# A change to a kernel

A Trainium2 kernel in raw Bass. Each change is traced through the code before it is run; then its result is given, and at the end why.

## The inputs

From the reference program:

~~~python
D_MODEL = 1024
BATCH = 1
SEQ = 256
DEPTH = 2
GRID_W = 64
CTX_LEN = 256
HEAD_DIM = 64
MIX_WIDTH = D_MODEL
A_HEADS = MIX_WIDTH // (2 * HEAD_DIM)
A_WIDTH = A_HEADS * HEAD_DIM
DECAY_LORA = 64
ICLR_LORA = 64
GATE_LORA = 128
B_HEADS = MIX_WIDTH // (2 * HEAD_DIM)
B_KV_HEADS = 2
WINDOW = 128
BLOCK = 128
C_HEADS = MIX_WIDTH // (2 * HEAD_DIM)
NA_KH = 8
NA_KW = 16
NA_QC = 16
NA_KC = 32
D_HEADS = MIX_WIDTH // (2 * HEAD_DIM)
D_KV_HEADS = 2
D_FF = 4 * D_MODEL
ROPE_BASE = 10000.0
NORM_EPS = 1e-6
GN_EPS = 64e-5
NEG_INF = -1e30
ATTN_SCALE = HEAD_DIM ** -0.5
N_EVEN = (DEPTH + 1) // 2
N_ODD = DEPTH // 2
A_IN = 3 * A_WIDTH + 2 * DECAY_LORA + 2 * ICLR_LORA + GATE_LORA
B_IN = (B_HEADS + 2 * B_KV_HEADS) * HEAD_DIM
C_IN = 3 * C_HEADS * HEAD_DIM
D_IN = (D_HEADS + 2 * D_KV_HEADS) * HEAD_DIM
EVEN_IN = A_IN + B_IN
ODD_IN = C_IN + D_IN
DEPTH_2 = 1
NSA_HEADS = 8
NSA_KV_GROUPS = 2
NSA_GROUP = NSA_HEADS // NSA_KV_GROUPS
NSA_HEAD_DIM = 64
ROPE_THETA = 500000.0
def setup_inputs(seed=0):
    out = dict(first_inputs(seed))
    for name, value in second_inputs(seed + 1).items():
        if name != "x":
            out[name + "_2"] = value
    return out
def setup_inputs(seed=0):
    import zlib
    import numpy as np
    out = dict(_drawn_inputs(seed))
    spreads = {}
    factors = {'a_w2': 8.0,
     'a_a0': 4.377,
     'a_gn_w': 3.195,
     'a_gn_b': 6.48,
     'b_sink': 8.0,
     'd_q_gain': 8.0,
     'd_k_gain': 8.0,
     'norm_mix_w_2': 4.207,
     'cmp_pe_k_2': 64.0,
     'cmp_pe_v_2': 64.0,
     'ret_gn_w_2': 8.0,
     'norm_ffn_w_2': 13.117,
     'ffn_conv_b_2': 26.881,
     'norm_final_w_2': 7.788,
     'c_rpb': 3.006}
    for name, (base, spread) in spreads.items():
        noise = np.random.default_rng([zlib.crc32(name.encode()), seed]).standard_normal(out[name].shape)
        drawn = base * np.exp(spread * noise) if base else spread * noise
        out[name] = jnp.asarray(drawn.astype(out[name].dtype))
    for name, factor in factors.items():
        out[name] = (out[name] * factor).astype(out[name].dtype)
    return out
~~~

## The kernel

This version passes the check below. Parts that the changes do not touch are left out, as marked.

~~~python
def program(nc, I, C, out):
    import math
    import concourse.bass as bass
    from concourse import mybir
    from contextlib import ExitStack
    F32, F32R = mybir.dt.float32, mybir.dt.float32r
    ALU = mybir.AluOpType
    ACT = mybir.ActivationFunctionType
    AX = mybir.AxisListType
    MUL, ADD, SUB, MAX = ALU.mult, ALU.add, ALU.subtract, ALU.max
    ctx = ExitStack()
    AREA = 53200
    WIN = []
    with ExitStack() as under:
        for i in range(AREA // 2048):
            WIN.append(under.enter_context(nc.sbuf_tensor(f"window{i}", [128, 2048], F32R)))
    arena = ctx.enter_context(nc.sbuf_tensor("arena", [128, AREA], F32))
    extra = ctx.enter_context(nc.sbuf_tensor("extra", [128, 3584], F32))
    banks = [ctx.enter_context(nc.psum_tensor(f"bank{i}", [128, 512], F32)) for i in range(8)]
    class Op:
        def __init__(self, fn, waits, compute):
            self.fn, self.waits, self.compute, self.marked, self.value = fn, waits, compute, False, 0
    class Queue:
        def __init__(self, name, chain):
            self.name, self.chain, self.ops, self.tail, self.owed = name, chain, [], None, []
            self.sem = ctx.enter_context(nc.semaphore("s_" + name))
        def add(self, fn, after=(), compute=True, place=None):
            waits = [t for t in after if t is not None]
            if place is None:
                waits += self.owed
                self.owed = []
            for t in waits:
                if t[0] != "dma":
                    t[1].marked = True
            op = Op(fn, waits, compute)
            if place is None:
                self.ops.append(op)
            else:
                self.ops.insert(self.ops.index(place) + 1, op)
            if compute and (place is None or place is self.tail):
                self.tail = op
            return (self, op)
        def last(self):
            return None if self.tail is None else (self, self.tail)
    PE, VE, SC, GP, SP = Queue("pe", False), Queue("ve", True), Queue("sc", True), Queue("gp", True), Queue("sp", False)
    ENG = [PE, VE, SC, GP]
    def done():
        return [q.last() for q in ENG if q.last() is not None]
    def barrier():
        t = done()
        for q in ENG:
            q.owed = [x for x in t if x[0] is not q] + q.owed
    n_sem = [0]
    def new_sem():
        n_sem[0] += 1
        return ctx.enter_context(nc.semaphore(f"s_d{n_sem[0]}"))
    def load(q, pairs, after=()):
        s = new_sem()
        for i, (dst, src) in enumerate(pairs):
            q.add(lambda e, dst=dst, src=src: e.dma_start(dst, src).then_inc(s, 16) and None,
                  after if i == 0 else (), compute=False)
        return ("dma", s, 16 * len(pairs))
    top = [0]
    def sb(*shape):
        n = 1
        for x in shape:
            n *= x
        a = arena[:, top[0]:top[0] + n]
        top[0] += n
        assert top[0] <= AREA, top[0]
        if len(shape) == 2:
            a = a.rearrange("p (a b) -> p a b", a=shape[0])
        elif len(shape) == 3:
            a = a.rearrange("p (a b c) -> p a b c", a=shape[0], b=shape[1])
        return a
    def sb_aligned(*shape):
        top[0] = (top[0] + 2047) // 2048 * 2048
        return sb(*shape)
    def rr(a, dt=None):
        c = a.offset % AREA
        span = sum((n - 1) * step for step, n in list(a.ap)[1:])
        assert c // 2048 == (c + span) // 2048 < len(WIN), (c, span)
        w = WIN[c // 2048][:, :]
        if dt is not None:
            w = w.bitcast(dt)
        ap = [list(x) for x in a.ap]
        ap[0][0] = w.ap[0][0]
        return bass.AP(tensor=w.tensor, offset=(a.offset // AREA) * 2048 + c % 2048, ap=ap)
    class Pair:
        def __init__(self, hi, lo):
            self.hi, self.lo = hi, lo
    idle = [(b, ()) for b in banks]
    def take():
        assert idle, "no bank"
        return idle.pop(0)
    def give(b, *t):
        idle.append((b, t))
    def mm(o, l, r, start=True, stop=True, after=(), skip=False):
        return PE.add(lambda e: e.matmul(o, l, r, start=start, stop=stop, skip_group_check=skip), after)
    def tr(o, i, idn, after=()):
        return PE.add(lambda e: e.transpose(o, i, idn), after)
    def act(o, i, f, after=(), **k):
        return SC.add(lambda e: e.activation(o, i, f, **k), after)
    def tt(o, a, b, op, after=(), q=VE):
        return q.add(lambda e: e.tensor_tensor(o, a, b, op), after)
    def ts(o, a, s1, s2, op0, op1=None, after=(), q=VE):
        if op1 is None:
            return q.add(lambda e: e.tensor_scalar(o, a, s1, None, op0), after)
        return q.add(lambda e: e.tensor_scalar(o, a, s1, s2, op0, op1), after)
    def stt(o, a, s, b, op0, op1, after=(), q=VE):
        return q.add(lambda e: e.scalar_tensor_tensor(out=o, in0=a, scalar=s, in1=b, op0=op0, op1=op1), after)
    def cp(o, i, after=(), q=VE):
        if q is SC:
            return act(o, i, ACT.Copy, after)
        return q.add(lambda e: e.tensor_copy(o, i), after)
    def recip(o, i, after=()):
        return VE.add(lambda e: e.reciprocal(o, i), after)
    def rmax(o, i, after=()):
        return VE.add(lambda e: e.tensor_reduce(o, i, AX.X, MAX), after)
    def zero(o, after=(), q=GP, v=0.0):
        return q.add(lambda e: e.memset(o, v), after)
    flip = [0]
    def ev(o, i, after=()):
        flip[0] ^= 1
        return cp(o, i, after, SC if flip[0] else VE)
    def split(raw, hi, lo, after, q=None):
        t = act(rr(hi), raw, ACT.Copy, after)
        return tt(rr(lo), raw, rr(hi, F32), SUB, [t], q=q or VE)
    xt_at = top[0]
    XT, XH = sb(8, 512), sb(8, 512)
    X = Pair(XH, XT)
    NSLOT = 4
    RING = [sb(2048) for _ in range(NSLOT)]
    ring_top = top[0]
    HIGH = [sb(2048) for _ in range(3)]
    high_top = top[0]
    h_at = top[0]
    H = sb(4, 1024)
    gb_at = top[0]
    GB = sb(2, 1024)
    VC = sb(512)
    MOD = [sb(48, 2), sb(48, 2)]
    DER = sb(8, 8, 2)
    SSQ = sb(4, 4)
    RS = sb(4, 4)
    DIAG = extra[:, 2048:2560].rearrange("p (a b) -> p a b", a=4)
    SV = sb(8, 32)
# ... lines 148 to 151 left out
    bones = sb(128)
    JUNK = extra[:, 2560:3584]
# ... lines 154 to 158 left out
    class Slot:
        pass
    def wload(parts):
        s = live[ring_at[0] % len(live)]
        ring_at[0] += 1
        for i, (dst, src) in enumerate(parts(RING[s])):
            SP.add(lambda e, dst=dst, src=src, s=s: e.dma_start(dst, src).then_inc(ring_sem[s], 16) and None,
                   ring_free[s] if i == 0 else (), compute=False)
            ring_n[s] += 16
        w = Slot()
        w.i, w.ap, w.tok, w.high = s, RING[s], ("dma", ring_sem[s], ring_n[s]), None
        return w
    def wfree(w, t):
        ring_free[w.i] = (t,)
        if w.high is not None:
            high_free[w.high] = (t,)
    high_free, high_at = [()] * 3, [0]
    early = [None]
    def part_ways(w, n):
        i = high_at[0] % 3
        high_at[0] += 1
        raw, hi = w.ap[:, 0:n], HIGH[i][:, 0:n]
        sc, ve = early[0] or (None, None)
        t = SC.add(lambda e: e.activation(rr(hi), raw, ACT.Copy), [w.tok, *high_free[i]], place=sc)
        t = VE.add(lambda e: e.tensor_tensor(rr(raw), raw, rr(hi, F32), SUB), [t], place=ve)
        early[0] = (SC.ops[-1], VE.ops[-1])
        w.high, w.tok = i, t
        return hi
    def cols(W, c0, n, k0=0, nk=8, whole=False):
        src = W[k0 * 128:(k0 + nk) * 128, c0:c0 + n].rearrange("(k p) f -> p k f", p=128)
        w = wload(lambda r: [(r[:, 0:nk * n].rearrange("p (k f) -> p k f", k=nk), src)])
        w.v = w.ap[:, 0:nk * n].rearrange("p (k f) -> p k f", k=nk)
        if whole:
            early[0] = (SC.ops[-1], VE.ops[-1]) if VE.ops else None
        else:
            w.v = Pair(part_ways(w, nk * n).rearrange("p (k f) -> p k f", k=nk), w.v)
        w.nk = nk
        return w
    def cols_of(W, pieces, nk=8):
        tot = sum(n for _, n in pieces)
        def parts(r):
            v = r[:, 0:nk * tot].rearrange("p (k f) -> p k f", k=nk)
            at, res = 0, []
            for c0, n in pieces:
                res.append((v[:, :, at:at + n], W[0:nk * 128, c0:c0 + n].rearrange("(k p) f -> p k f", p=128)))
                at += n
            return res
# ... lines 206 to 210 left out
    def mm3(o, l, r, start, stop, after=()):
        mm(o, rr(l[0]), rr(r[0]), start, False, after)
        mm(o, rr(l[0]), rr(r[1]), False, False)
        return mm(o, rr(l[1]), rr(r[0]), False, stop)
    def fm(w, f0, x, n, after=()):
        b, free = take()
        for k in range(w.nk):
            t = mm3(b[:, 0:n], [a[:, k, f0:f0 + 128] for a in (w.v.hi, w.v.lo)], [a[:, k, 0:n] for a in (x.hi, x.lo)],
                    k == 0, k == w.nk - 1, [w.tok, *free, *after] if k == 0 else ())
        return b, t
    def tm(w, f0, nf, x, tok, after=()):
        b, free = take()
        s = slice(tok * 128, tok * 128 + 128)
        for k in range(w.nk):
            t = mm3(b[:, 0:nf], [a[:, k, s] for a in (x.hi, x.lo)], [a[:, k, f0:f0 + nf] for a in (w.v.hi, w.v.lo)],
                    k == 0, k == w.nk - 1, [w.tok, *free, *after] if k == 0 else ())
        return b, t
    def by_tokens(w, f0, x, ntok, tmp):
        b, t = fm(w, f0, x, ntok * 128)
        t = cp(tmp[:, 0:ntok * 128], b[:, 0:ntok * 128], [t], SC)
        give(b, t)
        b, free = take()
        for k in range(ntok):
            t = tr(b[:, k * 128:k * 128 + 128], tmp[:, k * 128:k * 128 + 128], ident, [t, *free] if k == 0 else ())
        return b, t
    t_id = load(SP, [(ident, C["ident"])])
    def load_h(after=()):
        return load(SC, [(H[:, 0:2, :], I["x"][0].rearrange("(t p) d -> p t d", p=128)),
                         (H[:, 2:4, :], I["ctx"][0].rearrange("(t p) d -> p t d", p=128))], after)
    mark = top[0]
    VR = [sb(128) for _ in range(4)]
    place, row, pairs = {}, 0, []
    def vec(name, ap):
        nonlocal row
        n = ap.shape[0]
        place[name] = (row, n)
        done_ = 0
        while done_ < n:
            m = min(n - done_, 128 - row % 128)
            pairs.append((VR[row // 128][row % 128:row % 128 + m, :], ap[done_:done_ + m, :]))
            row += m
            done_ += m
    def rows(ap):
        return ap.rearrange("(n q) -> n q", q=128)
# ... lines 255 to 284 left out
    b, free = take()
    t = tr(b[:, 0:16], VR[0][0:16, :], ident[0:16, 0:16], [t_v0, t_id, *free])
    t0 = cp(VC[:, 0:16], b[:, 0:16], [t])
    give(b, t0)
    def col(name, j=0, n=1):
        r = place[name][0]
        return VC[:, r + j:r + j + n]
    act(SV[:, :, 0], col("c", 0, 8), ACT.Silu, [t0, zero(SV, q=VE)])
    t_sv = act(SV[:, :, 1], col("c_ctx", 0, 8), ACT.Silu)
    b, free = take()
# ... lines 295 to 299 left out
    t_vc = t
    def modulation(i, f0=0, f1=24):
        last = None
        for s in range(f0, f1):
            w = cols(I["w_ada"][i], s * 256, 256, whole=True)
            b, free = take()
            for k in range(8):
                q = 32 * (k % 4)
                t = mm(b[q:q + 32, 0:256], SV[:, k, :], w.v[:, k, :], k < 4, k >= 4, [w.tok, t_sv, *free] if k == 0 else ())
            wfree(w, t)
            r = arow[s % 2]
            t = cp(r, b[:, 0:256], [t, arow_free[s % 2]], SC)
            give(b, t)
            if last is not None:
                turn_row(i, *last)
            last = s, t
            yield
        turn_row(i, *last)
    def turn_row(i, s, t):
        r = arow[s % 2]
        b, free = take()
        for f in range(2):
            t = mm(b[:, 2 * f:2 * f + 2], r[:, f * 128:f * 128 + 128], sel, after=[t, t_id, *free])
        arow_free[s % 2] = t
        bias = col("b_ada" + str(i), 2 * s, 2).unsqueeze(2).to_broadcast([128, 2, 2])
        t = tt(MOD[i][:, 2 * s:2 * s + 2, :], b[:, 0:4].rearrange("p (a s) -> p a s", s=2), bias, ADD, [t])
        give(b, t)
    def run(*gens):
        gens = list(gens)
        while gens:
            for g in list(gens):
                if next(g, done) is done:
                    gens.remove(g)
    def staggered_(gens):
        going, gens = [], list(gens)
        while gens or going:
            if gens:
                going.append(gens.pop(0))
            for g in list(going):
                if next(g, done) is done:
                    going.remove(g)
            yield
    def staggered(gens):
        run(staggered_(gens))
    def by(n, g):
        for i, x in enumerate(g):
            if i % n == n - 1:
                yield x
    gain_made = []
    def gains(i, g, part, d):
        gain_made[:] = [stt(DER[:, d, :, :], MOD[i][:, part * 8:part * 8 + 8, :], 1.0,
                            col(g + str(i), 0, 8).unsqueeze(2).to_broadcast([128, 8, 2]), ADD, MUL)]
    def spread(vecs, dst, after=()):
        for half in range(2):
            b, free = take()
            for j in range(4):
                t = mm(b[:, j * 128:j * 128 + 128], vecs(half * 4 + j).to_broadcast([128, 128]), ident,
                       after=[*after, *free] if j == 0 else ())
            t = ev(dst[:, half * 512:half * 512 + 512], b[:, :], [t])
            give(b, t)
        return t
    def gate_cols(i, g, part):
        d = 4 + 2 * i + (part == 5)
        return d, tt(DER[:, d, :, :], MOD[i][:, part * 8:part * 8 + 8, :],
                     col(g + str(i), 0, 8).unsqueeze(2).to_broadcast([128, 8, 2]), MUL)
    def gate_rows(dt, streams, after):
        d, t = dt
        for s in range(streams):
            spread(lambda k: DER[:, d, k, s:s + 1], GB[:, s, :], [t, *after])
    def rstd_of(x, n, eps, k, junk, after=()):
        a, b_ = tiny[:, 4 * k:4 * k + 1], tiny[:, 4 * k + 1:4 * k + 2]
        t = act(junk, x, ACT.Square, after, accum_out=a)
        t = ts(b_, a, 1.0 / n, eps, MUL, ADD, [t])
        t = act(b_, b_, ACT.Sqrt, [t])
        return recip(tiny[:, 4 * k + 2:4 * k + 3], b_, [t]), tiny[:, 4 * k + 2:4 * k + 3]
    def turn(src, ntok, dst, gain=None, shift=None, after=(), nf=8):
        for k in range(ntok):
            for q in range(0, nf, 4):
                b, free = take()
                for j in range(4):
                    t = tr(b[:, j * 128:j * 128 + 128], src[:, k, (q + j) * 128:(q + j) * 128 + 128], ident,
                           [*after, *free] if j == 0 else ())
                hi, lo = [a[:, q:q + 4, k * 128:k * 128 + 128] for a in (dst.hi, dst.lo)]
                if gain is None:
                    tv = split(b[:, :].rearrange("p (a c) -> p a c", a=4), hi, lo, [t])
                    give(b, tv)
                    continue
                for j in range(4):
                    o, i = dst.lo[:, q + j, k * 128:k * 128 + 128], b[:, j * 128:j * 128 + 128]
                    s = 0 if k < 2 else 1
                    g = gain(q + j, s)
                    if q:
                        t1 = act(o, i, ACT.Identity, [t], scale=g, bias=shift(q + j, s) if shift else 0.0)
                    elif shift:
                        t1 = ts(o, i, g, shift(q + j, s), MUL, ADD, [t])
                    else:
                        t1 = ts(o, i, g, None, MUL, None, [t])
                give(b, t1)
                split(lo, hi, lo, [t1])
        return [SC.last(), VE.last()]
    def normed(k, gain, shift, before=None, after=()):
        t = before(k) if before else None
        yield
        t = act(JUNK, H[:, k, :], ACT.Square, [t, *after], accum_out=RS[:, k, 0:1])
        yield
        t = ts(RS[:, k, 1:2], RS[:, k, 0:1], 1.0 / 1024, 1e-6, MUL, ADD, [t])
        t = act(RS[:, k, 1:2], RS[:, k, 1:2], ACT.Sqrt, [t])
        t = recip(RS[:, k, 2:3], RS[:, k, 1:2], [t])
        t = ts(DIAG[:, k, :], ident, RS[:, k, 2:3], None, MUL, None, after)
        yield
        s, made = 0 if k < 2 else 1, []
        for q in (0, 4):
            b, free = take()
            for j in range(4):
                tp = mm(b[:, j * 128:j * 128 + 128], H[:, k, (q + j) * 128:(q + j) * 128 + 128], DIAG[:, k, :],
                        after=[t, *free] if j == 0 else ())
            for j in range(4):
                o, i, g = X.lo[:, q + j, k * 128:k * 128 + 128], b[:, j * 128:j * 128 + 128], gain(q + j, s)
                if q:
                    t1 = act(o, i, ACT.Identity, [tp, *after, *gain_made], scale=g, bias=shift(q + j, s) if shift else 0.0)
                elif shift:
                    t1 = ts(o, i, g, shift(q + j, s), MUL, ADD, [tp, *after])
                else:
                    t1 = ts(o, i, g, None, MUL, None, [tp, *after])
            give(b, t1)
            made.append(t1)
        yield
        parts = [[a[:, q:q + 4, k * 128:k * 128 + 128] for a in (X.lo, X.hi)] for q in (0, 4)]
        th = [act(rr(hi), lo, ACT.Copy, [t]) for (lo, hi), t in zip(parts, made)]
        yield
        for (lo, hi), t in zip(parts, th):
            tt(rr(lo), lo, rr(hi, F32), SUB, [t])
        yield
    def norm_turn(ntok, gain, shift, before=None, after=()):
        staggered(normed(k, gain, shift, before, after) for k in range(ntok))
        return [VE.last()]
    def residual(O, after=()):
        def add(k):
            t = VE.add(lambda e: e.tensor_reduce(RS[:, k, 0:1], SSQ[:, k, :], AX.X, ADD), [SC.last()])
            t = ts(RS[:, k, 1:2], RS[:, k, 0:1], 1.0 / 1024, 1e-6, MUL, ADD, [t])
            t = act(RS[:, k, 1:2], RS[:, k, 1:2], ACT.Sqrt, [t])
            t = recip(RS[:, k, 2:3], RS[:, k, 1:2], [t])
            return stt(H[:, k, :], O[:, k, :], RS[:, k, 2:3], H[:, k, :], MUL, ADD, after)
        return add
    def out_proj(parts, x, ntok, O, after, ready=None, add=False, gate=False, then=()):
        going = []
        for c in range(4):
            bs = [take() for _ in range(ntok)]
            at, tot = 0, sum(p[2] for p in parts)
            for W, k0, nk in parts:
                w = cols(W, c * 256, 256, k0, nk)
                end = c == 3 and at + nk == tot
                steps = [(k, m) for m in range(ntok) for k in range(nk)] if end else [(k, m) for k in range(nk) for m in range(ntok)]
                for k, m_ in steps:
                    b, free = bs[m_]
                    s, i = slice(m_ * 128, m_ * 128 + 128), at + k
                    dep = [w.tok, *free, *after] if k == 0 else []
                    t = mm3(b[:, 0:256], [a[:, i, s] for a in (x.hi, x.lo)], [a[:, k, :] for a in (w.v.hi, w.v.lo)],
                            i == 0, i == tot - 1, dep + (ready[i] if ready and c == 0 else []))
                    if end and k == nk - 1:
                        out_block(O, c, m_, b, t, add, gate)
                        if then:
                            going.append(then[m_])
                            going = [g for g in going if next(g, done) is not done]
                at += nk
                wfree(w, t)
            if c < 3:
                for m_ in range(ntok):
                    out_block(O, c, m_, bs[m_][0], t, add, gate)
        run(*going)
    def out_block(O, c, m_, b, t, add, gate):
        s = slice(c * 256, c * 256 + 256)
        o, i, r = O[:, m_, s], b[:, 0:256], GB[:, m_ // 2, s]
# ... lines 473 to 485 left out
    def ffn(i, ntok, xr, gain, shift):
        n = ntok * 128
        nt = 8192 // n
        h1 = Pair(sb_aligned(nt, n), sb_aligned(nt, n))
        O = sb(ntok, 1024)
        W = I["w_ff2"][i]
        gate = gate_cols(i, "g_post_ff", 5)
        for part in range(32 // nt):
            ready, later = [], []
            was = done() if part else xr
            for j in range(nt):
                if j % 2 == 0:
                    w = cols(I["w_ff1"][i], (part * nt + j) * 128, 256)
                b, t = fm(w, (j % 2) * 128, X, n, xr if j == 0 else ())
                if j % 2:
                    wfree(w, t)
                raw, hi = h1.lo[:, j, :], h1.hi[:, j, :]
                if n == 512 or j % 2:
                    t1 = act(raw, b[:, 0:n], ACT.Relu, [t, *was])
                    give(b, t1)
                    t1 = tt(raw, raw, raw, MUL, [t1], q=GP if n == 256 else VE)
                else:
                    t1 = act(raw, b[:, 0:n], ACT.Relu, [t, *was])
                    give(b, t1)
                    t1 = tt(raw, raw, raw, MUL, [t1])
                later.append((raw, hi, raw, [t1]))
                if len(later) > 2:
                    ready.append([split(*later.pop(0))])
                if part == 0 and j == 3:
                    gate_rows(gate, ntok // 2, [VE.last()])
            ready += [[split(*x)] for x in later]
            parts = [(W, part * nt + k, 8) for k in range(0, nt, 8)]
            end = part == 32 // nt - 1
            x_read = [PE.last()]
            out_proj(parts, h1, ntok, O, (), ready, part > 0, end,
                     [normed(k, gain, shift, residual(O), x_read) for k in range(ntok)] if end else ())
        return [VE.last()]
    def attend(items, after):
        NP, NT = 4, 3
        P = [GB.rearrange("p a b -> p (a b)")[:, i * 512:i * 512 + 512] for i in range(NP)]
        PT = [extra[:, i * 512:i * 512 + 512] for i in range(NT)]
        st = sb(NP, 8)
        p_free, pt_free = [()] * NP, [()] * NT
        ready, obank = {}, [None]
        def first(i):
            it = items[i]
# ... lines 532 to 539 left out
            if it.get("sink") is not None:
                t = ts(s[:, 1:2], s[:, 0:1], it["sink"], -1.0, MAX, MUL)
            else:
                t = ts(s[:, 1:2], s[:, 0:1], -1.0, None, MUL)
# ... lines 544 to 561 left out
        def second(i):
            it = items[i]
            b, free = take()
            for x, (c0, kw, _) in enumerate(it["kts"]):
                t = tr(b[0:kw, x * 128:x * 128 + 128], P[i % NP][:, c0:c0 + kw], ident,
                       [ready[i], *free] if x == 0 else ())
            p_free[i % NP] = (t,)
            nk = len(it["kts"])
            kw = max(k for _, k, _ in it["kts"])
            t = act(PT[i % NT][0:kw, 0:nk * 128], b[0:kw, 0:nk * 128], ACT.Copy, [t, *pt_free[i % NT], *(after if i < NT else ())])
            give(b, t)
            ready[i] = t
# ... lines 574 to 597 left out
    def rotate(x, n, R, cos, sin, tmp, after, outs=None):
        b, free = take()
        t = mm(b[:, 0:n], R, x, after=[*after, *free])
        t1 = tt(tmp, b[:, 0:n], sin, MUL, [t])
        give(b, t1)
        tt(x, x, cos, MUL)
        for i, o in enumerate(outs or ()):
            s = slice(64 * i, 64 * i + 64)
            t = tt(o[s], x[s], tmp[s], ADD)
        return t if outs else tt(x, x, tmp, ADD)
    def head_sums(x, sq, n, after, scale=None):
        k = {} if scale is None else {"scale": scale}
        t = act(sq, x, ACT.Square, after, **k)
        b, free = take()
        t = mm(b[:, 0:n], bones, sq, after=[t, *free])
        return b, t
    stores = []
    at_x = lambda i: (lambda f, s: DER[:, i, f, s:s + 1], lambda f, s: MOD[i][:, f, s:s + 1])
    tiles = [normed(k, *at_x(0), after=[t_h]) for k in range(4)]
    for n in range(3):
        for g in tiles:
            next(g)
    run(modulation(0, 0, 8))
    top[0] = mark
    gains(0, "g_pre_mix", 1, 0)
    staggered(tiles)
    xr = [VE.last()]
    m_layer = top[0]
    OT = sb_aligned(8, 512)
    m_out = top[0]
    pA = sb(15, 512)
    m_b = top[0]
    qB, qZ = sb(4, 256), sb(8, 512)
    kB = sb(2, 512)
    vB = sb(4, 128)
    PT0 = GB[:, 0, 0:512]
# ... lines 634 to 637 left out
    t_c = load(SC, [(Rx, C["Rax"]), (cosx, C["cosax"]), (sinx, C["sinax"]), (wmask, C["wmask"]),
                    (snk[0:1, :], I["b_sink"])], done())
    tt(mu0, col("a_mu_prev", 0, 15), col("a_mu_next", 0, 15), ADD)
    ts(mu0, mu0, -1.0, 1.0, MUL, ADD)
    W = I["w_in_even"][0]
    xb = xr
    def a_proj():
        for j in range(15):
            if j % 2 == 0:
                w = cols(W, j * 128, min(256, 1920 - j * 128))
            b, t = fm(w, (j % 2) * 128, X, 512)
            if j % 2 or j == 14:
                wfree(w, t)
            o = pA[:, j, :].rearrange("p (s t) -> p s t", s=2)
            i = b[:, :].rearrange("p (s t) -> p s t", s=2)
            t = act(pA[:, j, :], b[:, :], ACT.Identity, [t], scale=mu0[:, j:j + 1])
            stt(o[:, :, 1:256], i[:, :, 0:255], col("a_mu_prev", j), o[:, :, 1:256], MUL, ADD, [t])
            t = stt(o[:, :, 0:255], i[:, :, 1:256], col("a_mu_next", j), o[:, :, 0:255], MUL, ADD)
            give(b, t)
            yield
        act(pA[:, 12, :], pA[:, 12, :], ACT.Tanh, [t])
        act(pA[:, 14, :], pA[:, 14, :], ACT.Sigmoid)
# ... lines 660 to 673 left out
        t1 = ev(kB[:, g, :], b[:, :], [t])
# ... lines 675 to 679 left out
    t1 = ev(vB, b[:, :].rearrange("p (k f) -> p k f", k=4), [t])
    give(b, t1)
    b, free = take()
# ... lines 683 to 689 left out
    tmp = sb(256)
    def b_rotate():
        t = [t_c, *done()]
        for j in range(4):
            rotate(qB[:, j, :], 256, Rx, cosx, sinx, tmp, t, [qZ[:, 2 * j + i, 0:256] for i in range(2)])
            yield
        for g in range(2):
            rotate(kB[:, g, 0:256], 256, Rx, cosx, sinx, tmp, t)
            yield
        yield from by(3, attend(items, [VE.last()]))
    items = []
    for pair in range(4):
        for h in (2 * pair, 2 * pair + 1):
            po, g = 64 * (h % 2), h // 4
            for qt in range(2):
                q = qZ[:, h, qt * 128:qt * 128 + 128]
                items.append(dict(
                    n=512, mms=[(q, kB[:, g, 0:512], 0, 512), (ident, wmask[:, qt, :], 0, 256)],
                    sink=snkb[:, h:h + 1], po=po, oc=qt * 128, begin=True, end=True,
                    kts=[(k * 128, 128, vB[:, k, g * 64:g * 64 + 64]) for k in range(4)],
                    open=h % 2 == 0 and qt == 0, close=OT[:, 4 + pair, 0:256] if h % 2 and qt else None))
        for h in (2 * pair, 2 * pair + 1):
            po, g = 64 * (h % 2), h // 4
            for qt in range(2):
                q = qZ[:, h, 256 + qt * 128:256 + qt * 128 + 128]
                items.append(dict(
                    n=256, mms=[(q, kB[:, g, 256:512], 0, 256)],
                    sink=snkb[:, h:h + 1], po=po, oc=qt * 128, begin=True, end=True,
                    kts=[(k * 128, 128, vB[:, 2 + k, g * 64:g * 64 + 64]) for k in range(2)],
                    open=h % 2 == 0 and qt == 0, close=OT[:, 4 + pair, 256:512] if h % 2 and qt else None))
    run(a_proj(), b_rotate())
    barrier()
    top[0] = m_b
    CH0 = math.exp(-0.5)
    NCH = 4
    del live[1:]
    spare = [(xt_at, xt_at + 8192), (ring_top - 6144, high_top), (h_at, h_at + 4096), (gb_at, gb_at + 2048)]
    def sp(*shape):
        n = 1
        for x in shape:
            n *= x
        for i, (a0, a1) in enumerate(spare):
            if a1 - a0 >= n:
                spare[i] = (a0 + n, a1)
                keep, top[0] = top[0], a0
                r = sb(*shape)
                top[0] = keep
                return r
        return sb(*shape)
    wide = [extra[:, i * 1024:i * 1024 + 1024] for i in range(3)]
    AR = [[sp(2, 512) for _ in range(2)], [a.rearrange("p (a b) -> p a b", a=2) for a in wide[0:2]]]
    BE = [[sp(512) for _ in range(2)], [wide[2][:, 0:512], wide[2][:, 512:1024]]]
    KA = [[sp(512) for _ in range(2)] for _ in range(2)]
    ET, FF, RT = [[sp(8, 128) for _ in range(2)] for _ in range(3)]
    VB = [sp(8, 128) for _ in range(2)]
    kb, sg, cu, ex, kk = [sp(512) for _ in range(5)]
    w2s, a2s, g2s, scanm = [sp(512) for _ in range(4)]
    tri, lvl = sp(2, 2, 128), sp(2, 6, 64)
    PC = sp(2, 8)
    Zb = extra[:, 3072:3584].rearrange("p (a b c) -> p a b c", a=2, b=2)
    ka1 = sp(4)
# ... lines 751 to 760 left out
        z.free = [zero(z.Q)]
# ... lines 762 to 767 left out
    HV = [(0, 64), (64, 128)]
    def product(l, r, after):
        b, free = take()
        l, r = (x if isinstance(x, list) else [x] for x in (l, r))
        for c in range(NCH):
            for i in range(len(l)):
                t = mm(b[:, c * 128:c * 128 + 128], l[i](c), r[i](c), i == 0, i == len(l) - 1,
                       [*after, *free] if c == 0 and i == 0 else ())
        return b, t
    def turned(src, dst, after):
        b, free = take()
        for c in range(3):
            mm(b[:, c * 128:c * 128 + 128], src[:, c * 64:c * 64 + 128], ident, after=[*after, *free] if c == 0 else ())
        mm(b[0:64, 384:512], src[:, 192:256], ident)
        t = mm(b[64:128, 384:512], src[:, 0:64], ident)
        cp(dst[0:64, :, 0:64], v4(b)[0:64, :, 0:64], [t], SC)
        cp(dst[64:128, 1:4, 64:128], v4(b)[64:128, 0:3, 64:128], (), SC)
        t = cp(dst[64:128, 0, 64:128], v4(b)[64:128, 3, 64:128], (), SC)
        give(b, t)
        return t
    at_ = lambda m: (lambda c: m[:, c, :])
    def unit(z, p, d, half, prepared):
        ar, be, ka, Vbd, PN = AR[p % 2], BE[p % 2], KA[p % 2], VB[p % 2], PNs[p]
        c0 = half * NCH
# ... lines 792 to 801 left out
        b2, t2 = product(at_(z.Q), at_(arv), dep)
# ... lines 803 to 805 left out
        t2 = cp(two(z.MK), twice(v4(b2)[:, :, 64:128]), (), SC)
# ... lines 807 to 812 left out
        b, free = take()
# ... lines 814 to 835 left out
        b, t1 = product(at_(z.LK), at_(vv), [t, tm_])
        t1 = cp(z.Q, v4(b), [t1], SC)
        give(b, t1)
        t2 = turned(ar[d][:, 0, w0:w1], z.LT, [t])
# ... lines 840 to 858 left out
        b, t = product([at_(z.TT), at_(z.LK)], [at_(vv), at_(z.T)], [t5])
        t = tt(FF[d][:, c0:c0 + NCH, :], v4(b), PN[:, d, c0:c0 + NCH].unsqueeze(2).to_broadcast([128, NCH, 128]), MUL, [t])
        give(b, t)
        b, t = product([at_(vv), at_(z.T)], [at_(z.MK), at_(z.MB)], [t4])
        y = c8(OT[:, p, :])[:, c0:c0 + NCH, :]
        for h0, h1 in HV:
            blk_ = v4(b)[h0:h1, :, h0:h1]
            t = cp(y[h0:h1], blk_, [t]) if d == 0 else tt(y[h0:h1], y[h0:h1], blk_, ADD, [t])
        give(b, t)
        z.free = [t]
    def prepare(p, free_):
        ar, be, ka, Vbd, PN = AR[p % 2], BE[p % 2], KA[p % 2], VB[p % 2], PNs[p]
        r, k, v = pA[:, p, :], pA[:, 4 + p, :], pA[:, 8 + p, :]
        b, t = head_sums(k, sg, 512, [*free_, *sg_read], col("a_k_k", p))
        yield
        t = ts(sg, b[:, :], 1e-24, None, MAX, None, [t])
        give(b, t)
        t = act(sg, sg, ACT.Sqrt, [t])
        yield
        recip(sg, sg, [t])
        tv = stt(kk, k, col("a_k_k", p), sg, MUL, MUL)
        for q in range(2):
            turned(v[:, 256 * q:256 * q + 256], Vbd[:, 4 * q:4 * q + 4, :], [*free_, t_zero])
            yield
        for d in range(2):
            s = slice(64 * d, 64 * d + 64)
            b, free = take()
            t = mm(b[:, :], w2s[s, p * 128:p * 128 + 128], pA[s, 12, :], after=[t_c, *free_, *free])
            t = act(sg, b[:, :], ACT.Sigmoid, [t, tv], bias=col("a_w0", 4 * d + p))
            give(b, t)
            b, free = take()
            t2 = mm(b[:, :], a2s[s, p * 128:p * 128 + 128], pA[s, 13, :], after=free)
            t2 = act(be[d], b[:, :], ACT.Sigmoid, [t2], bias=col("a_a0", 4 * d + p))
            give(b, t2)
            yield
            tv = VE.add(lambda e: e.tensor_tensor_scan(cu, scanm, sg, 0.0, MUL, ADD), [t])
            t = act(PC[:, d, :], c8(cu)[:, :, 63], ACT.Exp, [tv], scale=-CH0)
            if d == 0:
                tt(c8(ex), c8(cu)[:, :, 63:64].to_broadcast([128, 8, 64]), c8(cu), SUB)
                tv = tt(cu, ex, sg, ADD, [t])
            else:
                tv = tt(ex, cu, sg, SUB)
            yield
            t = act(sg, ex, ACT.Exp, [tv], scale=-CH0)
            act(ex, ex, ACT.Exp, scale=CH0)
            t1 = act(cu, cu, ACT.Exp, scale=CH0)
            ts(ka[d], be[d], col("a_k_a", p), ka1[:, p:p + 1], MUL, ADD, [t2])
            tt(ka[d], ka[d], k, MUL)
            if d == 0:
                cp(kb, ka[d])
            else:
                tt(kb, kb, ka[d], ADD)
            yield
            tt(be[d], be[d], kk, MUL)
            tt(be[d], be[d], sg, MUL, [t])
            tv = tt(ka[d], ka[d], sg, MUL)
            yield
            tt(ar[d][:, 0, :], cu, kk, MUL, [t1])
            tt(ar[d][:, 1, :], ex, r, MUL)
            if d == 0:
                cp(PN[:, d, 0:7], PC[:, d, 1:8])
                cp(PN[:, d, 7:8], PC[:, d, 0:1])
            else:
                cp(PN[:, d, 1:8], PC[:, d, 0:7])
                cp(PN[:, d, 0:1], PC[:, d, 7:8])
            yield
        t = stt(kb, kb, col("a_r_k", p), r, MUL, MUL)
        b, free = take()
        t = mm(b[:, :], bones, kb, after=[t, *free])
        t = tt(k, b[:, :], v, MUL, [t])
        give(b, t)
        sg_read[:] = [t]
        prepared[p] = done()
    order = [[4, 5, 6, 7, 0, 1, 2, 3], [7, 6, 5, 4, 3, 2, 1, 0]]
    chains = []
    def chain(p, finished, pn):
        dep = finished
        yacc, tmp = OT[:, p, :], pA[:, p, :]
        z = [FF[d][:, order[d][0], :] for d in range(2)]
        for i in range(1, 8):
            cs = [order[d][i] for d in range(2)]
            if i < 7:
                b, free = take()
                for d in range(2):
                    t = mm(b[:, d * 128:d * 128 + 128], ET[d][:, cs[d], :], z[d], after=[*dep, *free] if d == 0 else ())
                zn = [Zb[:, i % 2, d, :] for d in range(2)]
                for d in range(2):
                    tz = stt(zn[d], b[:, d * 128:d * 128 + 128], pn[:, d, cs[d]:cs[d] + 1], FF[d][:, cs[d], :], MUL, ADD, [t])
                give(b, tz)
            b2, free2 = take()
            for d in range(2):
                t = mm(b2[:, d * 128:d * 128 + 128], z[d], RT[d][:, cs[d], :], after=[*dep, *free2] if d == 0 else ())
            chain_read[:] = [t]
            for d in range(2):
                for h0, h1 in HV:
                    y = yacc[h0:h1, cs[d] * 64:cs[d] * 64 + 64]
                    t = tt(y, y, b2[h0:h1, d * 128 + h0:d * 128 + h1], ADD, [t])
            give(b2, t)
            z, dep = zn, [tz]
            yield
        chains.pop(0)
        b, free = take()
        t = mm(b[:, :], bones, yacc, after=[VE.last(), *free])
        t = stt(yacc, b[:, :], -1.0 / 64, yacc, MUL, ADD, [t])
        give(b, t)
        yield
        b, t = head_sums(yacc, tmp, 512, [t])
        t = ts(tmp, b[:, :], 1.0 / 64, 64e-5, MUL, ADD, [t])
        give(b, t)
        t = act(tmp, tmp, ACT.Sqrt, [t])
        yield
        recip(tmp, tmp, [t])
        tt(yacc, yacc, tmp, MUL)
        ts(yacc, yacc, col("a_gn_w", p), col("a_gn_b", p), MUL, ADD)
        tt(yacc, yacc, pA[:, 4 + p, :], ADD)
        b, free = take()
        t = mm(b[:, :], g2s[:, p * 128:p * 128 + 128], pA[:, 14, :], after=free)
        t = tt(yacc, b[:, :], yacc, MUL, [t])
        give(b, t)
    PNs = [sp(2, 8) for _ in range(4)]
    sg_read, chain_read, prepared, pending = [], [], {}, []
    run(prepare(0, start))
    left = iter([(0, i) for i in range(8, 24)] + [(1, i) for i in range(24)])
    def conditions(n):
        for i, f in [x for _, x in zip(range(n), left)]:
            for t in modulation(i, f, f + 1):
                yield
                yield
    for p in range(4):
        ok = prepared[p]
        units = [unit(sets[2 * d + h], p, d, h, ok) for d in range(2) for h in range(2)]
        more = [prepare(p + 1, [*start, *ok, *([] if p == 0 else ended)])] if p < 3 else []
        run(*pending, *units, *more, conditions(10))
        chains.append(p)
        ended = done()
        pending = [chain(p, ended, PNs[p])]
    gate = gate_cols(0, "g_post_mix", 2)
    run(*pending)
    barrier()
    live.extend((1, 2, 3))
    ring_free[1:] = [tuple(done())] * 3
    high_free[:] = [tuple(done())] * 3
# ... lines 1001 to 1003 left out
    OP = Pair(sb_aligned(8, 512), OT)
    early[0] = (SC.ops[-1], VE.ops[-1])
    gate_rows(gate, 2, was)
    ready = [[split(OT[:, k, :], OP.hi[:, k, :], OT[:, k, :], was)] for k in range(8)]
    O = sb(4, 1024)
    gains(0, "g_pre_ff", 4, 1)
    ff_x = lambda i, d: (lambda f, s: DER[:, d, f, s:s + 1], lambda f, s: MOD[i][:, 24 + f, s:s + 1])
    out_proj([(I["w_out"][0], 0, 8)], OP, 4, O, (), ready, gate=True,
             then=[normed(k, *ff_x(0, 1), residual(O, [t_h]), [t_h, *was]) for k in range(4)])
    xr = [VE.last()]
    barrier()
    top[0] = m_layer
    gains(1, "g_pre_mix", 1, 2)
    xr = ffn(0, 4, xr, lambda f, s: DER[:, 2, f, s:s + 1], lambda f, s: MOD[1][:, f, s:s + 1])
    barrier()
    top[0] = m_layer
    OT = sb_aligned(8, 256)
    m_c = top[0]
    Rx, cosx, sinx, cmask, flipm = sb(128), sb(256), sb(256), sb(256), sb(128)
# ... lines 1023 to 1038 left out
    W = I["w_in_odd"][0]
# ... lines 1040 to 1050 left out
        t1 = ev(kD[:, g, :], b[:, :], [t])
# ... lines 1052 to 1056 left out
    t1 = ev(vD, b[:, :].rearrange("p (k f) -> p k f", k=4), [t])
# ... lines 1058 to 1088 left out
    for qt in range(2):
        tt(bias[:, qt, :, :], bias[:, qt, :, :], cmask.unsqueeze(1).to_broadcast([128, 8, 256]), ADD, [t_c, t_b], q=GP)
    TMP, SQ = [sb(512) for _ in range(2)], [sb(512) for _ in range(2)]
    qg = sb(1)
    ts(qg, col("d_q_gain"), 0.125, None, MUL)
    def d_rotate(n_):
        tmp, sq = TMP[n_], SQ[n_]
        start, was = done(), ()
        for x, n, g, o in ([(qD[:, j, :], 256, qg, [qZ[:, 2 * j, :], qZ[:, 2 * j + 1, :]]) for j in range(4)] +
                           [(kD[:, j, :], 512, col("d_k_gain"), None) for j in range(2)])[n_::2]:
            b, t = head_sums(x, sq[:, 0:n], n, start)
            yield
            t = ts(tmp[:, 0:n], b[:, 0:n], 1.0 / 64, 1e-6, MUL, ADD, [t, *was])
            give(b, t)
            t = act(tmp[:, 0:n], tmp[:, 0:n], ACT.Sqrt, [t])
            yield
            recip(tmp[:, 0:n], tmp[:, 0:n], [t])
            t = stt(x, x, g, tmp[:, 0:n], MUL, MUL)
            yield
            rotate(x[:, 0:256], 256, Rx, cosx, sinx, tmp[:, 0:256], [t_c, t], o)
            yield
    run(c_proj(), d_rotate(0), d_rotate(1))
    items = []
    for kind in "CD":
        for pair in range(4):
            for h in (2 * pair, 2 * pair + 1):
                po, g = 64 * (h % 2), h // 4
                for qt in range(2):
# ... lines 1117 to 1123 left out
                    dst = OT[:, (0 if kind == "C" else 4) + pair, :]
                    items.append(dict(n=512, mms=mms, po=po, oc=qt * 128, begin=True, end=True, kts=kts,
                                      open=h % 2 == 0 and qt == 0, close=dst if h % 2 and qt else None))
    run(attend(items, done()))
    barrier()
    top[0] = m_c
    OP = Pair(sb_aligned(8, 256), OT)
    gate_rows(gate_cols(1, "g_post_mix", 2), 1, done())
    ready = []
    for k in range(0, 8, 2):
        ready += [[split(OT[:, k:k + 2, :], OP.hi[:, k:k + 2, :], OT[:, k:k + 2, :], ())]] * 2
    O = sb(2, 1024)
    gains(1, "g_pre_ff", 4, 3)
    x_read = [PE.last()]
    out_proj([(I["w_out"][1], 0, 8)], OP, 2, O, (), ready, gate=True,
             then=[normed(k, *ff_x(1, 3), residual(O), x_read) for k in range(2)])
    xr = [VE.last()]
    barrier()
    top[0] = m_layer
    xr = ffn(1, 2, xr, lambda f, s: col("norm_mix_w_2", f), None)
    barrier()
    top[0] = m_layer
    W = I["w_in_2"][0]
    oN, oNh = sb_aligned(4, 256), sb(4, 256)
    ga = sb(2, 2048)
    qr, kr, vr, gr = sb(4, 256), sb(4, 256), sb(2, 1024), sb(2, 1024)
# ... lines 1150 to 1181 left out
        t1 = ev(vsw[:, k, :], b[:, 0:256], [t])
# ... lines 1183 to 1188 left out
    t1 = act(gt, b[:, 0:256].rearrange("p (k f) -> p k f", k=2)[:, :, 0:24], ACT.Sigmoid, [t])
# ... lines 1190 to 1280 left out
    run(n_prepare(), r_proj())
    def branch(Wb, x, nk, g0, add, after, t_g=None):
        for c in range(4):
            bs = [take() for _ in range(2)]
# ... lines 1285 to 1303 left out
    Z = sb(2, 1024)
# ... lines 1305 to 1310 left out
    ST = [sb(384) for _ in range(4)]
# ... lines 1312 to 1315 left out
        b, free = take()
# ... lines 1317 to 1356 left out
    def z_turn(c):
        b, free = take()
        for j in range(2):
            for k in range(2):
                t = tr(b[:, (2 * j + k) * 128:(2 * j + k) * 128 + 128], Z[:, k, c * 256 + j * 128:c * 256 + j * 128 + 128],
                       ident, [VE.last(), *free] if j + k == 0 else ())
        hi, lo = [a[:, 2 * c:2 * c + 2, :].rearrange("p a b -> p (a b)") for a in (zT.hi, zT.lo)]
        give(b, split(b[:, :], hi, lo, [t]))
        return [VE.last()]
# ... lines 1366 to 1378 left out
    xr = norm_turn(2, lambda f, s: col("norm_ffn_w_2", f), None, None, done())
    aT = Pair(sb_aligned(24, 256), sb(24, 256))
    U = [sb(256) for _ in range(4)]
    u_free, ready, later = [()] * 4, [], []
    def gated(j, t):
        u = U[j % 4]
        if j < 22:
            u_free[j % 4] = (act(aT.lo[:, j, :], u, ACT.Silu, [t]),)
        else:
            a, ah = aT.lo[:, j - 22, :], aT.hi[:, j - 22, :]
            ready.append([split(a, ah, a, [t])])
    W = I["w_ffn_up_2"][0]
# ... lines 1391 to 1411 left out
    W = I["w_ffn_down_2"][0]
    O = sb(2, 1024)
# ... lines 1414 to 1422 left out
    for q_ in ENG + [SP]:
        if q_.chain:
            prev = None
            for op in q_.ops:
                if op.compute:
                    if prev is not None:
                        op.waits.append((q_, prev))
                        prev.marked = True
                    prev = op
# ... lines 1432 to 1458 left out
def tables():
# ... lines 1460 to 1463 left out
    T = {"ident": np.eye(128), "bones": np.kron(np.eye(2), np.ones((64, 64)))}
    def rot(n, half, width):
        m = np.zeros((128, 128))
        for base in range(0, 128, width):
            for i in range(half):
                m[base + half + i, base + i] = -1.0
                m[base + i, base + half + i] = 1.0
        return m
# ... lines 1472 to 1491 left out
    NEG = f(-1e30)
# ... lines 1493 to 1506 left out
    L = np.zeros((128, 2, 6, 64))
# ... lines 1508 to 1524 left out
_INS = ["x", "c", "ctx", "c_ctx", "w_ada", "b_ada", "g_pre_mix", "g_post_mix", "g_pre_ff", "g_post_ff", "w_in_even",
# ... lines 1526 to 1530 left out
def kernel(**inputs):
# ... lines 1532 to 1537 left out
    for name in _INS:
        a = np.ascontiguousarray(inputs[name])
        arrays["in_" + name] = a
        I[name] = nc.dram_tensor("in_" + name, a.shape, mybir.dt.float32, kind="ExternalInput").ap()
    for name, a in tables().items():
        arrays["t_" + name] = a
        C[name] = nc.dram_tensor("t_" + name, a.shape, mybir.dt.float32, kind="ExternalInput").ap()
    out = nc.dram_tensor("out_0", (1, 256, 1024), mybir.dt.float32, kind="ExternalOutput").ap()
# ... lines 1546 to 1549 left out
~~~

## The check

Each version is built for the chip and then run in the instruction-level simulator with its race detector on. The run must end, and the outputs must be finite and agree with the reference within bounds. A version can fail by a data race, a semaphore race, a deadlock, NaN or inf, wrong values, a read of memory that it has not written, or a refusal by the build. The simulator fills memory that was never written with NaN and refuses most reads of bytes that still belong to an earlier tile.

## Change 1, to the kernel above

~~~diff
--- before.py
+++ after.py
@@ -397,6 +397,10 @@
                 give(b, t1)
                 split(lo, hi, lo, [t1])
         return [SC.last(), VE.last()]
+    x_made = []
+    def x_ready():
+        r = x_made[-8:]
+        return r
     def normed(k, gain, shift, before=None, after=()):
         t = before(k) if before else None
         yield
@@ -427,12 +431,12 @@
         parts = [[a[:, q:q + 4, k * 128:k * 128 + 128] for a in (X.lo, X.hi)] for q in (0, 4)]
         th = [act(rr(hi), lo, ACT.Copy, [t]) for (lo, hi), t in zip(parts, made)]
         yield
-        for (lo, hi), t in zip(parts, th):
-            tt(rr(lo), lo, rr(hi, F32), SUB, [t])
+        for (lo, hi), t, q in zip(parts, th, (VE, GP)):
+            x_made.append(tt(rr(lo), lo, rr(hi, F32), SUB, [t], q=q))
         yield
     def norm_turn(ntok, gain, shift, before=None, after=()):
         staggered(normed(k, gain, shift, before, after) for k in range(ntok))
-        return [VE.last()]
+        return x_ready()
     def residual(O, after=()):
         def add(k):
             t = VE.add(lambda e: e.tensor_reduce(RS[:, k, 0:1], SSQ[:, k, :], AX.X, ADD), [SC.last()])
@@ -519,7 +523,7 @@
             x_read = [PE.last()]
             out_proj(parts, h1, ntok, O, (), ready, part > 0, end,
                      [normed(k, gain, shift, residual(O), x_read) for k in range(ntok)] if end else ())
-        return [VE.last()]
+        return x_ready()
     def attend(items, after):
         NP, NT = 4, 3
         P = [GB.rearrange("p a b -> p (a b)")[:, i * 512:i * 512 + 512] for i in range(NP)]
@@ -621,7 +625,7 @@
     top[0] = mark
     gains(0, "g_pre_mix", 1, 0)
     staggered(tiles)
-    xr = [VE.last()]
+    xr = x_ready()
     m_layer = top[0]
     OT = sb_aligned(8, 512)
     m_out = top[0]
@@ -717,7 +721,7 @@
                     sink=snkb[:, h:h + 1], po=po, oc=qt * 128, begin=True, end=True,
                     kts=[(k * 128, 128, vB[:, 2 + k, g * 64:g * 64 + 64]) for k in range(2)],
                     open=h % 2 == 0 and qt == 0, close=OT[:, 4 + pair, 256:512] if h % 2 and qt else None))
-    run(a_proj(), b_rotate())
+    run(a_proj(), b_rotate(), modulation(0, 8, 16))
     barrier()
     top[0] = m_b
     CH0 = math.exp(-0.5)
@@ -876,7 +880,7 @@
         t = act(sg, sg, ACT.Sqrt, [t])
         yield
         recip(sg, sg, [t])
-        tv = stt(kk, k, col("a_k_k", p), sg, MUL, MUL)
+        tv = stt(kk, k, col("a_k_k", p), sg, MUL, MUL, cu_read)
         for q in range(2):
             turned(v[:, 256 * q:256 * q + 256], Vbd[:, 4 * q:4 * q + 4, :], [*free_, t_zero])
             yield
@@ -891,7 +895,7 @@
             t2 = act(be[d], b[:, :], ACT.Sigmoid, [t2], bias=col("a_a0", 4 * d + p))
             give(b, t2)
             yield
-            tv = VE.add(lambda e: e.tensor_tensor_scan(cu, scanm, sg, 0.0, MUL, ADD), [t])
+            tv = VE.add(lambda e: e.tensor_tensor_scan(cu, scanm, sg, 0.0, MUL, ADD), [t, *cu_read])
             t = act(PC[:, d, :], c8(cu)[:, :, 63], ACT.Exp, [tv], scale=-CH0)
             if d == 0:
                 tt(c8(ex), c8(cu)[:, :, 63:64].to_broadcast([128, 8, 64]), c8(cu), SUB)
@@ -902,19 +906,19 @@
             t = act(sg, ex, ACT.Exp, [tv], scale=-CH0)
             act(ex, ex, ACT.Exp, scale=CH0)
             t1 = act(cu, cu, ACT.Exp, scale=CH0)
-            ts(ka[d], be[d], col("a_k_a", p), ka1[:, p:p + 1], MUL, ADD, [t2])
-            tt(ka[d], ka[d], k, MUL)
+            t2 = ts(ka[d], be[d], col("a_k_a", p), ka1[:, p:p + 1], MUL, ADD, [t2])
+            tt(ka[d], ka[d], k, MUL, [t2], q=GP)
             if d == 0:
-                cp(kb, ka[d])
+                cp(kb, ka[d], (), GP)
             else:
-                tt(kb, kb, ka[d], ADD)
-            yield
-            tt(be[d], be[d], kk, MUL)
-            tt(be[d], be[d], sg, MUL, [t])
-            tv = tt(ka[d], ka[d], sg, MUL)
-            yield
-            tt(ar[d][:, 0, :], cu, kk, MUL, [t1])
-            tt(ar[d][:, 1, :], ex, r, MUL)
+                tt(kb, kb, ka[d], ADD, q=GP)
+            yield
+            tt(be[d], be[d], kk, MUL, q=GP)
+            tt(be[d], be[d], sg, MUL, [t], q=GP)
+            tv = tt(ka[d], ka[d], sg, MUL, q=GP)
+            yield
+            tt(ar[d][:, 0, :], cu, kk, MUL, [t1], q=GP)
+            cu_read[:] = [tt(ar[d][:, 1, :], ex, r, MUL, q=GP)]
             if d == 0:
                 cp(PN[:, d, 0:7], PC[:, d, 1:8])
                 cp(PN[:, d, 7:8], PC[:, d, 0:1])
@@ -922,7 +926,7 @@
                 cp(PN[:, d, 1:8], PC[:, d, 0:7])
                 cp(PN[:, d, 0:1], PC[:, d, 7:8])
             yield
-        t = stt(kb, kb, col("a_r_k", p), r, MUL, MUL)
+        t = stt(kb, kb, col("a_r_k", p), r, MUL, MUL, cu_read)
         b, free = take()
         t = mm(b[:, :], bones, kb, after=[t, *free])
         t = tt(k, b[:, :], v, MUL, [t])
@@ -957,8 +961,10 @@
             z, dep = zn, [tz]
             yield
         chains.pop(0)
+        t_y = VE.last()
+        yield
         b, free = take()
-        t = mm(b[:, :], bones, yacc, after=[VE.last(), *free])
+        t = mm(b[:, :], bones, yacc, after=[t_y, *free])
         t = stt(yacc, b[:, :], -1.0 / 64, yacc, MUL, ADD, [t])
         give(b, t)
         yield
@@ -976,9 +982,9 @@
         t = tt(yacc, b[:, :], yacc, MUL, [t])
         give(b, t)
     PNs = [sp(2, 8) for _ in range(4)]
-    sg_read, chain_read, prepared, pending = [], [], {}, []
+    cu_read, sg_read, chain_read, prepared, pending = [], [], [], {}, []
     run(prepare(0, start))
-    left = iter([(0, i) for i in range(8, 24)] + [(1, i) for i in range(24)])
+    left = iter([(0, i) for i in range(16, 24)] + [(1, i) for i in range(24)])
     def conditions(n):
         for i, f in [x for _, x in zip(range(n), left)]:
             for t in modulation(i, f, f + 1):
@@ -988,7 +994,7 @@
         ok = prepared[p]
         units = [unit(sets[2 * d + h], p, d, h, ok) for d in range(2) for h in range(2)]
         more = [prepare(p + 1, [*start, *ok, *([] if p == 0 else ended)])] if p < 3 else []
-        run(*pending, *units, *more, conditions(10))
+        run(*pending, *units, *more, conditions(8))
         chains.append(p)
         ended = done()
         pending = [chain(p, ended, PNs[p])]
@@ -1010,7 +1016,7 @@
     ff_x = lambda i, d: (lambda f, s: DER[:, d, f, s:s + 1], lambda f, s: MOD[i][:, 24 + f, s:s + 1])
     out_proj([(I["w_out"][0], 0, 8)], OP, 4, O, (), ready, gate=True,
              then=[normed(k, *ff_x(0, 1), residual(O, [t_h]), [t_h, *was]) for k in range(4)])
-    xr = [VE.last()]
+    xr = x_ready()
     barrier()
     top[0] = m_layer
     gains(1, "g_pre_mix", 1, 2)
@@ -1103,6 +1109,7 @@
             t = act(tmp[:, 0:n], tmp[:, 0:n], ACT.Sqrt, [t])
             yield
             recip(tmp[:, 0:n], tmp[:, 0:n], [t])
+            yield
             t = stt(x, x, g, tmp[:, 0:n], MUL, MUL)
             yield
             rotate(x[:, 0:256], 256, Rx, cosx, sinx, tmp[:, 0:256], [t_c, t], o)
@@ -1137,7 +1144,7 @@
     x_read = [PE.last()]
     out_proj([(I["w_out"][1], 0, 8)], OP, 2, O, (), ready, gate=True,
              then=[normed(k, *ff_x(1, 3), residual(O), x_read) for k in range(2)])
-    xr = [VE.last()]
+    xr = x_ready()
     barrier()
     top[0] = m_layer
     xr = ffn(1, 2, xr, lambda f, s: col("norm_mix_w_2", f), None)
~~~

### Trace

1. The hunks, in order.
- `x_made`/`x_ready()`: new list of tokens; the last eight are returned.
- `normed`: the low-part subtraction of the second half of X (q=4) moves from VE to GP; `norm_turn`, `ffn` and three `xr =` lines now return `x_ready()`.
- `run(a_proj(), b_rotate(), modulation(0, 8, 16))`: weight ring, `arow`, MOD[0] columns 16–31.
- `prepare`: list `cu_read`; the products on ka, kb, be and ar move from VE to GP; waits are added on kk, the scan and the final kb.
- `chain`: captures `t_y`, then yields.
- `left` starts at 16; `conditions(8)`.
- `d_rotate`: one more yield.

2. Does the GP subtraction have its inputs? It waits on `th`, the SC copy that made hi. That copy waits on `made`, the SC writer of the q=4 half of lo. All operands are in SBUF, so GP may touch them.

3. Do readers of X wait for both halves? Four tiles append eight tokens, and `x_made[-8:]` covers them. Two tiles append four, so the slice adds four old ones, which are harmless. The `ffn` reader takes `xr if j == 0`, and PE is in order. The first readers after `xb = xr` sit in left-out lines. After the three later norms a `barrier()` makes the next PE op wait for GP's last op. Nothing printed is missing.

4. Does modulation upset the ring? With four live slots the loads are: a_proj slot 0, modulation slots 1 and 2, a_proj (j=2) slot 3, modulation slots 0 and 1, a_proj (j=4) slot 2. Slot 0 is freed at j=1, before its reload in the j=2 round. Slot 2's modulation matmuls were emitted two rounds before a_proj reuses it. `part_ways` places its ops at the queue ends recorded at the previous load, and each slot's freeing PE op was emitted before that point, so no cycle forms. `modulation` and `a_proj` give their banks back before each yield. The place of `arow` is left out.

5. Counts: `left` now has 8 + 24 = 32 entries, and four calls of 8 drain it. `modulation(0, 8, 16)` fills columns 16–31, so parts 2 and 3 of MOD[0] are present and part 4 comes from entries 16–19.

6. `prepare`, shared buffers. Is sg overwritten while GP reads it? The d=1 sigmoid waits on `tv`, now the GP op `tt(ka[d], ka[d], sg, MUL, q=GP)`, which follows the be op on GP's chain. For the next p, `sg_read` follows the kb `stt`, which waits on `cu_read`. Closed.

7. cu and ex: GP reads cu, then ex; `cu_read` is the later op. The scan waits `[t, *cu_read]`, and the VE write of ex follows the scan. On the read side GP waits on `t1`, the last of three SC exps, so ex is ready too. kk is guarded by `cu_read`. GP's first write of kb waits on `t2`, a VE op behind the previous p's `tt(k, ...)`, which waited for the PE read of kb. All hold.

8. Which waits left VE with the moved ops? The old VE stream had `tt(be[d], be[d], sg, MUL, [t])` with t the SC exp into sg, and `tt(ar[d][:, 0, :], cu, kk, MUL, [t1])`. Both made VE wait for SC ops later than the PC exp. What remained on VE behind them is `cp(PN[:, d, ...], PC[:, d, ...])`, with no wait of its own. PC is written by SC: `t = act(PC[:, d, :], c8(cu)[:, :, 63], ACT.Exp, [tv], scale=-CH0)`.

9. Does another VE op still order PC? For d=0, yes: `tv = tt(cu, ex, sg, ADD, [t])` has t equal to the PC exp, so VE passes it before the copies.

For d=1 the VE stream after the scan is:
- `tv = tt(ex, cu, sg, SUB)`, with no after;
- `t2 = ts(ka[d], be[d], ..., [t2])`;
- `cp(PN[:, d, 1:8], PC[:, d, 0:7])`;
- `cp(PN[:, d, 0:1], PC[:, d, 7:8])`.

The only SC wait is the incoming t2, the be sigmoid. On SC the order is: sg sigmoid, be sigmoid, PC exp, sg exp, ex exp, cu exp. So t2 lies before the PC exp and says nothing of it. The scan's own wait is the sg sigmoid plus `cu_read` from d=0, earlier still.

10. Could another generator's VE op supply the order? For p=0, `run(prepare(0, start))` has one generator, so nothing is interleaved between the scan and the copies. GP does wait on t and t1, but after the d=1 scan VE waits on GP only at `t = stt(kb, kb, ..., cu_read)`, emitted after the PN copies. VE's chain orders VE with itself only. The Trainium skill states that engines run in parallel and synchronise only through semaphores.

So SC's write of PC[:, 1, :] and VE's read of it both wait on the scan, and neither waits on the other. Timing would probably favour SC, since eight columns finish while VE does two 512-wide ops, so the values may come out right. The access is still unordered.

11. Other places. In `chain`, `t_y` is taken after the last yacc add, so the later matmul still waits for it. In `d_rotate`, the new yield separates two VE ops on buffers private to the generator (`TMP[n_]`, its own x). The tail `tt(k, b[:, :], v, MUL, [t])` writes k after `cu_read`, so GP's read of k is over.

12. Ranking. The unordered pair on PC[:, 1, :] exists on every schedule of `prepare(0)`, because no semaphore links the SC exp to the VE copies. No hang, build refusal or space fault follows from the printed lines. The race detector is expected to report the PC write on SC against the VE copy into PN, in the d=1 pass of the first prepare.

Verdict before the run: it fails with a data race (chance of passing: 5 in 100).

### Result

The version read memory that it had not written, or went out of bounds.

~~~text
RuntimeError: Attempt to read data for sbuf tensor arena (id: 31) accessed memory that's potentially conflicting with
  - window10 (line 16, 
~~~

## Trying a fix

Steps 9 and 10 found it. `PC` lies at `arena` columns 21248 to 21263, inside `window10` (20480 to 22527), formerly `HIGH[2]`, so an early VE read of `PC[:, 1, :]` fits the cut message. The d=1 branch needs the wait that d=0 has.

~~~diff
--- before.py
+++ after.py
@@ -902,5 +902,5 @@
                 tv = tt(cu, ex, sg, ADD, [t])
             else:
-                tv = tt(ex, cu, sg, SUB)
+                tv = tt(ex, cu, sg, SUB, [t])
             yield
             t = act(sg, ex, ACT.Exp, [tv], scale=-CH0)
~~~

At that line `t` is the SC exp that writes `PC[:, d, :]`, so VE's chain puts both `PN` copies behind it. The exp itself waits only on the scan, already emitted earlier on VE, so no cycle forms and no space is added. The risk left is a second fault behind this one, in the modulation now beside `a_proj` or in a left-out reader of X; the printed moves to GP look ordered. Chance of passing: 83 in 100.

The patched version passed the check.

The patched version passed, so adding the missing wait was enough; it was not run on a chip. The patch cures the fault. It also holds the d=1 `SUB` and `ts`, which do not read `PC`, behind the exp, so that overlap is given up. The forecast's "waits only on the scan" is false: `Queue("sc", True)` also chains the exp to the SC op before it, still without a cycle.

## Why change 1 failed

A chain orders one engine with itself; a read of another engine's write needs a wait on that write or on any op ordered after it, on that engine or on another engine that waited for it. In the passing kernel the VE products on sg and cu, with `[t]` and `[t1]`, gave that order before the copies. A chip could be harmed too: the Trainium skill says engines synchronise only through semaphores, so `PN` could take stale bytes (not run).

The trace in hindsight. Steps 8 to 10 found the right pair and the lost waits. The weak places are step 10, "Timing would probably favour SC", and step 12, which expected a race report and said that no space fault follows from the printed lines. It was not checked what `PC`'s bytes held before the exp. Summing the `sp` sizes places them in reused space, and the stated check refuses most reads of bytes that still belong to an earlier tile.

The timing guess counted only an eight-column exp. The Trainium skill puts sigmoid and exp in different named sets and a switch near 2.66 µs; ACT runs two sigmoids just before. By its formulas the two 512-wide VE ops take less than that. The exp arriving last was therefore plausible, though the runs do not show the cause of the delay.

Step 4's slot numbers may be only relative: the eight loads of `modulation(0, 0, 8)` bring four slots back to slot 0, but left-out lines before the run may load more. By its own numbering, slot 2 is reused three rounds after its modulation load, not two. Step 3 also counts low: four later norms are followed by a `barrier()`, and the readers after `norm_turn(2, ...)` sit in left-out lines. Neither slip bears on the fault. The patched version showed no second fault.

To carry over. When ops move off a chained queue, list the waits they carried and the later ops there that relied on them. If such an op reads a buffer's first write in reused space, work out whose bytes lie there and forecast a stale read as well as a race.
